# A change to a kernel

A Trainium2 kernel in Tile for eight cores. Each change is traced through the code before it is run; then its result is given, and at the end why.

## The inputs

From the reference program:

~~~python
D_MODEL = 1024
BATCH = 1
SEQ = 512
DEPTH = 2
CHUNK = 64
HEAD_DIM = 64
D_MIX = D_MODEL
FOX_HEADS = 4
FOX_W = FOX_HEADS * HEAD_DIM
QUERY_BLOCK = 128
S5_CH = 256
S5_GROUP = 16
S5_GROUPS = S5_CH // S5_GROUP
S5_STATE = 64
S5_LAM_RE_MAX = -1e-4
RET_HEADS = 4
RET_W = RET_HEADS * HEAD_DIM
SWA_HEADS = 4
SWA_KV_HEADS = 2
SWA_Q_W = SWA_HEADS * HEAD_DIM
SWA_KV_W = SWA_KV_HEADS * HEAD_DIM
SWA_WINDOW = 128
SWA_WIN_CHUNKS = SWA_WINDOW // CHUNK
ROPE_THETA = 10000.0
D_FF = 2816
PLE_DIM = 256
RMS_EPS = 1e-6
IN_SPLITS = (FOX_W, FOX_W, FOX_W, FOX_HEADS, S5_CH, RET_W, RET_W, RET_W, RET_W, SWA_Q_W, SWA_KV_W, SWA_KV_W)
D_IN = 3 * FOX_W + FOX_HEADS + S5_CH + 4 * RET_W + SWA_Q_W + 2 * SWA_KV_W
kernel_name = "hybrid_parallel_heads_streaming_encoder"
~~~

The reference program's inputs, by name, type and shape, before any split over the cores:

~~~text
x: bfloat16 [1, 512, 1024]
p: bfloat16 [2, 1, 512, 256]
norm_ff1: bfloat16 [2, 1024]
w1_ff1: bfloat16 [2, 1024, 2816]
w3_ff1: bfloat16 [2, 1024, 2816]
w2_ff1: bfloat16 [2, 2816, 1024]
norm_mix: bfloat16 [2, 1024]
w_in: bfloat16 [2, 1024, 2564]
fox_b_f: bfloat16 [2, 4]
fox_q_gain: bfloat16 [2, 64]
fox_k_gain: bfloat16 [2, 64]
s5_lam_re: bfloat16 [2, 16, 64]
s5_lam_im: bfloat16 [2, 16, 64]
s5_log_dt: bfloat16 [2, 16]
s5_b_re: bfloat16 [2, 16, 64, 16]
s5_b_im: bfloat16 [2, 16, 64, 16]
s5_c_re: bfloat16 [2, 16, 16, 64]
s5_c_im: bfloat16 [2, 16, 16, 64]
s5_d: bfloat16 [2, 256]
s5_w_glu: bfloat16 [2, 256, 256]
s5_b_glu: bfloat16 [2, 256]
swa_q_gain: bfloat16 [2, 64]
swa_k_gain: bfloat16 [2, 64]
swa_sinks: bfloat16 [2, 4]
w_out: bfloat16 [2, 1024, 1024]
norm_ff2: bfloat16 [2, 1024]
w1_ff2: bfloat16 [2, 1024, 2816]
w3_ff2: bfloat16 [2, 1024, 2816]
w2_ff2: bfloat16 [2, 2816, 1024]
norm_ple: bfloat16 [2, 1024]
w_ple_gate: bfloat16 [2, 1024, 1024]
w_ple_proj: bfloat16 [2, 256, 1024]
~~~

## The kernel

This version passes the check below. Parts that the changes do not touch are left out, as marked.

~~~python
import numpy as np
import ml_dtypes
from concourse import mybir
import concourse.bass as bass
BF = mybir.dt.bfloat16
F32 = mybir.dt.float32
F16 = mybir.dt.float16
AF = mybir.ActivationFunctionType
OP = mybir.AluOpType
AX = mybir.AxisListType
CORES = ("core_a", "core_b", "hbm")
GROUPS = [list(range(8))]
NEG = -1.0e30
EPS = 1e-6
FOX, RET, SWA, S5 = 0, 1, 2, 3
TYPE_ROW0 = {FOX: 0, S5: 256, RET: 512, SWA: 768}
def input_shard_spec():
    spec = {}
    for n in ("w1_ff1", "w3_ff1", "w1_ff2", "w3_ff2"):
        spec[n] = (None, None, CORES)
    for n in ("w2_ff1", "w2_ff2"):
        spec[n] = (None, CORES, None)
    for n in ("s5_lam_re", "s5_lam_im", "s5_log_dt", "s5_b_re", "s5_b_im", "s5_c_re", "s5_c_im", "s5_d"):
        spec[n] = (None, CORES)
    return spec
def _shared_consts():
# ... lines 27 to 32 left out
    for m in range(128):
        if m % 64 < 32:
            perm[m + 32, m] = -1.0
        else:
            perm[m - 32, m] = 1.0
    q = np.arange(128)[:, None]
    j = np.arange(128)[None, :]
    maskc = np.where(j <= q, 0.0, NEG)
    caus = np.where(q <= j, 1.0, 0.0)
    qc = np.arange(128)[:, None] // 64
    kc = (np.arange(256)[None, :] - 128) // 64
    maska = np.where((kc <= qc) & (kc >= qc - 1), 0.0, NEG)
    z = np.zeros((128, 4, 224))
# ... lines 46 to 50 left out
C_ID, C_ONES, C_BO, C_PERM, C_MASKC, C_CAUS, C_MASKA, C_Z = 0, 128, 256, 384, 512, 640, 768, 1024
C_LEN = 1024 + 896
def _rope_tab():
    inv = 1.0 / (10000.0 ** (np.arange(0, 64, 2, dtype=np.float64) / 64))
    ang = np.arange(512, dtype=np.float64)[None, :] * inv[:, None]
    return np.cos(ang), np.sin(ang)
def _rope12():
    c, s = _rope_tab()
    out = np.zeros((128, 2, 512))
    for o in (0, 32, 64, 96):
        out[o:o + 32, 0] = c
        out[o:o + 32, 1] = s
    return out.astype(np.float16)
def _rope_ret():
    c, s = _rope_tab()
    t = np.arange(512, dtype=np.float64)[None, :]
    res = np.zeros((4, 128, 2, 512))
    for h in range(4):
        lg = np.log1p(-np.exp2(-5.0 - h))
        for blk, f in ((0, np.exp(lg * t)), (64, np.exp(-lg * t) * 0.125)):
            for o in (0, 32):
                res[h, blk + o:blk + o + 32, 0] = c * f
                res[h, blk + o:blk + o + 32, 1] = s * f
    return res.astype(ml_dtypes.bfloat16)
def kernel(tc, ins, outs):
    nc = tc.nc
    out = outs[0]
    V, A, P, T = nc.vector, nc.scalar, nc.gpsimd, nc.tensor
    cst_d = nc.inline_tensor(_shared_consts(), name="cst_d")
    rope12_d = nc.inline_tensor(_rope12(), name="rope12_d")
    ropeR_d = nc.inline_tensor(_rope_ret(), name="ropeR_d")
    pid = nc.sync.partition_id()
    with (
        tc.sbuf_pool(name="per", bufs=1) as per,
        tc.sbuf_pool(name="wk", bufs=2) as wk,
        tc.sbuf_pool(name="sm", bufs=2) as sm,
        tc.psum_pool(name="psu", bufs=2) as psu,
        tc.psum_pool(name="psd", bufs=2) as psd,
        tc.psum_pool(name="psa", bufs=4) as psa,
    ):
        def pt(shape, dt, name):
            return per.tile(shape, dt, name=name)
        def bank(pool, name, dt=F32, n=512):
            t = pool.tile([128, n], dt, name=name, tag="bank")
            return t
        NOSYNC = mybir.DependencyInfo(mybir.DependencyClass.NoSync, mybir.DependencyReason.DATA)
        act_mark = [None]
        act_all = []
        def act(*args, **kw):
            i = A.activation(*args, **kw)
            if act_mark[0] is not None:
                tc.add_manual_dep(i.ins, act_mark[0].ins.name, NOSYNC, reason="act table order")
            act_all.append(i)
            return i
        def act_table(name):
            i = A.preload_act_table_set(name)
            for j in act_all:
                tc.add_manual_dep(i.ins, j.ins.name, NOSYNC, reason="act table order")
            act_all.clear()
            act_mark[0] = i
# ... lines 111 to 114 left out
        xt = wk.tile([64, 1024], BF, name="xt", tag="rs12", bufs=1)
        nc.sync.dma_start(
            out=xt[:], in_=ins["x"][0].rearrange("(a s) d -> a s d", a=2)[:, bass.ds(pid * 32, 32), :])
        ident = cst[:, C_ID:C_ID + 128]
# ... lines 119 to 123 left out
        maska = cst[:, C_MASKA:C_MASKA + 256]
        id16 = pt([128, 128], F16, "id16")
        V.tensor_copy(id16[:], ident)
        loads = []
        eng_i = [0]
        def wload(dst, src, gate=3):
            i = nc.sync.dma_start(out=dst, in_=src)
            if gate and len(loads) >= gate:
                tc.add_manual_dep(i.ins, loads[-gate].ins.name,
                                  mybir.DependencyInfo(mybir.DependencyClass.Sync, mybir.DependencyReason.DATA),
                                  reason="pace loads")
            loads.append(i)
            return i
        FW = {}
        def load_ffn(l, w, gate=3):
            n = "ff%d" % w
            w1 = wk.tile([128, 8, 352], BF, name="w1_%d_%d" % (l, w), tag="w1", bufs=2)
            w3 = wk.tile([128, 8, 352], BF, name="w3_%d_%d" % (l, w), tag="w3", bufs=2)
            w2 = wk.tile([128, 3, 1024], BF, name="w2_%d_%d" % (l, w), tag="w2", bufs=2)
# ... lines 143 to 152 left out
        MW = {}
        h_ = pid // 2
        kv_ = pid // 4
        def load_mix(l):
            wi = ins["w_in"][l].rearrange("(k p) f -> p k f", p=128)
            w12 = wk.tile([128, 8, 384], BF, name="w12_%d" % l, tag="w12", bufs=1)
            wv = wk.tile([128, 8, 130], BF, name="wv_%d" % l, tag="wv", bufs=1)
# ... lines 160 to 169 left out
            wg = wk.tile([128, 8, 256], BF, name="wg_%d" % l, tag="wg", bufs=1)
# ... lines 171 to 173 left out
        OW = {}
        def load_out(l):
            glu = wk.tile([128, 2, 256], BF, name="glu_%d" % l, tag="glu", bufs=1)
            wload(glu[:], ins["s5_w_glu"][l].rearrange("(k p) f -> p k f", p=128))
            wo = wk.tile([128, 8, 1024], BF, name="wo_%d" % l, tag="wo", bufs=1)
            so = ins["w_out"][l].rearrange("(k p) f -> p k f", p=128)
            for k in range(8):
                wload(wo[:, k], so[:, k])
            OW[l] = (glu, wo)
        PW = {}
        def load_ple(l):
            wpg = wk.tile([128, 8, 1024], BF, name="wpg_%d" % l, tag="wpg", bufs=1)
            so = ins["w_ple_gate"][l].rearrange("(k p) f -> p k f", p=128)
            for k in range(8):
                wload(wpg[:, k], so[:, k])
            wpp = wk.tile([128, 2, 1024], BF, name="wpp_%d" % l, tag="wpp", bufs=1)
            wload(wpp[:], ins["w_ple_proj"][l].rearrange("(k p) f -> p k f", p=128))
            PW[l] = (wpg, wpp)
        load_ffn(0, 1, gate=0)
        rows = pt([128, 128], BF, "rows")
        V.memset(rows[:], 0.0)
        for i, n in enumerate(("norm_mix", "norm_ff2", "norm_ple")):
            nc.sync.dma_start(out=rows[16 * i:16 * i + 16, :], in_=ins[n][:, :].rearrange("l (k p) -> (l k) p", p=128))
        for i, n in enumerate(("fox_q_gain", "fox_k_gain", "swa_q_gain", "swa_k_gain")):
            nc.sync.dma_start(out=rows[64 + 2 * (i // 2):66 + 2 * (i // 2), 64 * (i % 2):64 * (i % 2) + 64], in_=ins[n][:, :])
        nc.sync.dma_start(out=rows[72:76, 0:64], in_=ins["s5_lam_re"].rearrange("l g p -> (l g) p"))
        nc.sync.dma_start(out=rows[76:80, 0:64], in_=ins["s5_lam_im"].rearrange("l g p -> (l g) p"))
        ldt = pt([4, 1], BF, "ldt")
        nc.sync.dma_start(out=ldt[:], in_=ins["s5_log_dt"].rearrange("l (g o) -> (l g) o", o=1))
        nc.sync.dma_start(out=cst[:, 384:C_LEN], in_=cst_d[:, 384:C_LEN])
        nc.sync.dma_start(out=rows[68:72, :], in_=ins["s5_b_glu"][:, :].rearrange("l (k p) -> (l k) p", p=128))
        rope12 = pt([128, 2, 512], F16, "rope12")
        nc.sync.dma_start(out=rope12[:], in_=rope12_d[:, :, :])
        ropeR = pt([128, 2, 512], BF, "ropeR")
        nc.sync.dma_start(out=ropeR[:], in_=ropeR_d[bass.ds(h_, 1)].rearrange("o p a f -> (o p) a f"))
        sinkb = pt([128, 2], BF, "sinkb")
        bfb = pt([128, 2], BF, "bfb")
        for t_, n in ((sinkb, "swa_sinks"), (bfb, "fox_b_f")):
            for l in range(2):
                nc.sync.dma_start(out=t_[:, l:l + 1], in_=ins[n][l:l + 1, bass.ds(h_, 1)].to_broadcast([128, 1]))
        dcol = pt([128, 2], BF, "dcol")
        V.memset(dcol[:], 0.0)
        s5u = pt([128, 4, 16], BF, "s5u")
        s5w = pt([128, 4, 16], BF, "s5w")
        nc.sync.dma_start(out=s5u[0:64], in_=ins["s5_b_re"].rearrange("l g p c -> p (l g) c"))
        nc.sync.dma_start(out=s5u[64:128], in_=ins["s5_b_im"].rearrange("l g p c -> p (l g) c"))
        cn1 = pt([128, 2, 128], BF, "cn1")
        cn2 = pt([128, 2, 128], BF, "cn2")
        V.memset(cn1[:], 0.0)
        V.memset(cn2[:], 0.0)
        nc.sync.dma_start(out=cn1[96:128, :, 0:64], in_=ins["s5_c_re"].rearrange("l g c p -> (g c) l p"))
        nc.sync.dma_start(out=cn1[96:128, :, 64:128], in_=ins["s5_c_im"].rearrange("l g c p -> (g c) l p"))
        nc.sync.dma_start(out=dcol[96:128, :], in_=ins["s5_d"].rearrange("l c -> c l"))
        load_mix(0)
        load_out(0)
        load_ffn(0, 2)
        ptk = []
        for l in range(2):
            t = pt([64, 256], BF, "ptk%d" % l)
            nc.sync.dma_start(
                out=t[:], in_=ins["p"][l, 0].rearrange("(a s) d -> a s d", a=2)[:, bass.ds(pid * 32, 32), :])
            ptk.append(t)
# ... lines 236 to 247 left out
        H = [pt([128, 8, 32], F32, "hA"), pt([128, 8, 32], F32, "hB")]
        px = bank(psu, "px", BF, 1024)
        for k in range(8):
            T.transpose(px[:, k * 64:(k + 1) * 64], xt[:, k * 128:(k + 1) * 128], ident[0:64, 0:64])
        for a in range(2):
            V.tensor_copy(H[a][:], px[:, 0:512].rearrange("p (k a t) -> p a k t", k=8, a=2)[:, a])
        p1 = bank(psd, "prow1", BF, 1024)
        T.transpose(p1[:, 0:16], rows1[:], ident[0:16, 0:16])
        gf1 = pt([128, 16], F32, "gf1")
        V.tensor_copy(gf1[:], p1[:, 0:16])
        colf = pt([128, 128], F32, "colf")
        gcol = pt([128, 4], F32, "gcol")
        nbglu = pt([128, 4], F32, "nbglu")
        sinkf = pt([128, 2], F32, "sinkf")
        bff = pt([128, 2], F32, "bff")
        def small_params():
            V.tensor_copy(rows[96:100, :], ldt[:].to_broadcast([4, 128]))
            prow = bank(psa, "prow", BF, 1024)
            T.transpose(prow[:, 0:128], rows[:], ident)
            V.tensor_copy(colf[:], prow[:, 0:128])
            V.tensor_copy(colf[64:128, 72:80], colf[0:64, 72:80])
            V.tensor_copy(gcol[:], colf[:, 64:68])
            V.tensor_scalar_mul(gcol[0:64], colf[0:64, 64:68], 0.125)
            V.tensor_scalar_mul(nbglu[:], colf[:, 68:72], -1.0)
        def gain(which, l):
            if which == 0:
                return gf1[:, l * 8:l * 8 + 8]
            o = (which - 1) * 16 + l * 8
            return colf[:, o:o + 8]
        def exch(dst, src, rep=None, rea=None, stream=None):
            kw = dict(repeat=rep) if rep else dict(rearrange=rea)
            with tc.collective(replica_groups=GROUPS, shared_outs=[dst], sems=1, stream=stream) as cc:
                (recv,) = cc.sems
                inc = cc.remote_dma_broadcast_einops(dst, src, remote_sem=recv, **kw)
                cc.wait_inc(recv, inc, acquire=[dst])
        def norm(a, which, l, name):
            h = H[a]
            g = gain(which, l)
            sq = sm.tile([128, 8, 32], BF, name="sq", tag="sq")
            V.tensor_tensor(sq[:], h[:], h[:], op=OP.mult)
            ps = bank(psd, "pnorm")
            for k in range(8):
                T.matmul(ps[:, 0:32], lhsT=ones, rhs=sq[:, k, :], start=k == 0, stop=k == 7)
            hg = sm.tile([128, 8, 32], F32, name="hg", tag="hg")
            V.tensor_tensor(hg[:], h[:], g.unsqueeze(2).to_broadcast([128, 8, 32]), op=OP.mult)
            ln = sm.tile([128, 32], F32, name="ln", tag="ln%d" % a)
            act(ln[:], ps[:, 0:32], AF.Ln, bias=epsc[:])
            rs = sm.tile([128, 32], F32, name="rs", tag="rs%d" % a)
            act(rs[:], ln[:], AF.Exp, scale=-0.5)
            xn = sm.tile([128, 8, 32], F16, name="xn", tag="xn%d" % a)
            V.tensor_tensor(xn[:], hg[:], rs[:].unsqueeze(1).to_broadcast([128, 8, 32]), op=OP.mult)
            return xn
        def gather(a, xn):
            X = wk.tile([128, 8, 8, 32], F16, name="X", tag="X%d" % a, bufs=1)
            exch(X[:], xn[:], rep="R p k t -> S p R k t", stream=a)
            return X
        def sigmoid_r(dst, src, n, scale=-1.0, bias=None, tag="sg"):
            e = wk.tile([128, 512], F32, name="sge", tag="sge")
            if bias is None:
                act(e[:, 0:n], src, AF.Exp, scale=scale)
            else:
                for (o, m, b) in bias:
                    act(e[:, o:o + m], src[:, o:o + m], AF.Exp, scale=scale, bias=b)
            V.tensor_scalar(e[:, 0:n], e[:, 0:n], 1.0e18, 1.0, op0=OP.min, op1=OP.add)
            act(e[:, 0:n], e[:, 0:n], AF.Ln)
            act(dst, e[:, 0:n], AF.Exp, scale=-1.0)
        def ffn_up(a, l, w, X):
            w1, w3, w2 = FW[l, w]
            g = wk.tile([128, 3, 256], F16, name="g", tag="g%d" % a, bufs=1)
            for m in range(3):
                sz = 128 if m < 2 else 96
                ps = bank(psu, "pup")
                for i, ww in ((0, w1), (1, w3)):
                    for k in range(8):
                        T.matmul(ps[0:sz, i * 256:(i + 1) * 256], lhsT=ww[:, k, m * 128:m * 128 + sz],
                                 rhs=X[:, :, k, :], start=k == 0, stop=k == 7)
                r = wk.tile([128, 256], F32, name="sgr", tag="sgr")
                sigmoid_r_p(r[0:sz], ps[0:sz, 0:256], sz)
                V.tensor_tensor(r[0:sz], ps[0:sz, 0:256], r[0:sz], op=OP.mult)
                V.tensor_tensor(g[0:sz, m], ps[0:sz, 256:512], r[0:sz], op=OP.mult)
            return g
        def sigmoid_r_p(dst, src, sz):
            e = wk.tile([128, 256], F32, name="sge", tag="sgeP")
            act(e[0:sz], src, AF.Exp, scale=-1.0)
            V.tensor_scalar(e[0:sz], e[0:sz], 1.0e18, 1.0, op0=OP.min, op1=OP.add)
            act(e[0:sz], e[0:sz], AF.Ln)
            act(dst, e[0:sz], AF.Exp, scale=-1.0)
        def ffn_down(a, l, w, g):
            w1, w3, w2 = FW[l, w]
            src = wk.tile([128, 8, 8, 32], F16, name="src", tag="src%d" % a, bufs=1)
            for mm in range(4):
                ps = bank(psd, "pdn")
                for i in range(2):
                    m = mm * 2 + i
                    for k in range(3):
                        sz = 128 if k < 2 else 96
                        T.matmul(ps[:, i * 256:(i + 1) * 256], lhsT=w2[0:sz, k, m * 128:(m + 1) * 128],
                                 rhs=g[0:sz, k, :], start=k == 0, stop=k == 2)
                o = src[:, :, mm * 2:mm * 2 + 2, :].rearrange("p s m t -> p m s t")
                i_ = ps[:].rearrange("p (m s t) -> p m s t", m=2, s=8)
                if mm != 2:
                    act(o, i_, AF.Copy)
                else:
                    V.tensor_copy(o, i_)
            rcv = wk.tile([128, 8, 256], F16, name="rcv", tag="rcv%d" % a, bufs=1)
            exch(rcv[:], src[:].rearrange("p s m t -> p s (m t)"), rea="R p S f -> S p R f", stream=a)
            ps = bank(psd, "psum")
            for r in range(8):
                T.matmul(ps[:, 0:256], lhsT=id16[:], rhs=rcv[:, r, :], start=r == 0, stop=r == 7)
            h = H[a][:].rearrange("p k t -> p (k t)")
            V.scalar_tensor_tensor(h, ps[:, 0:256], 0.5, h, op0=OP.mult, op1=OP.add)
        QF = [pt([66, 256], F16, "QF%d" % a) for a in range(2)]
        QA = [pt([64, 256], F16, "QA%d" % a) for a in range(2)]
        RQ = [pt([64, 256], BF, "RQ%d" % a) for a in range(2)]
        KF = pt([66, 512], F16, "KF")
        KA = pt([64, 512], F16, "KA")
        RK = pt([64, 512], BF, "RK")
        VV = pt([128, 4, 128], F16, "VV")
        c01 = pt([128, 1], F32, "c01")
        def mixer_init():
            for a in range(2):
                V.memset(QF[a][64:66, :], 64.0)
            V.memset(c01[:], 1.0 / 64)
            V.memset(c01[0:1], 0.0)
            V.tensor_copy(sinkf[:], sinkb[:])
            V.tensor_copy(bff[:], bfb[:])
        TAB = {}
        mag = pt([128, 4], F32, "mag")
        s5s = pt([128, 24, 4], F32, "s5s")
        BW, CW, DW = {}, {}, {}
        def s5_scalars():
            s = lambda i: s5s[:, i, :]
            lre, th, dt, k, r, ab = s(0), s(1), s(2), s(3), s(4), s(5)
            lim = colf[:, 76:80]
            act(dt, colf[:, 96:100], AF.Exp)
            V.tensor_scalar_min(lre, colf[:, 72:76], -1e-4)
            V.tensor_tensor(th, lim, dt, op=OP.mult)
            V.tensor_tensor(s(6), lre, dt, op=OP.mult)
            act(mag[:], s(6), AF.Exp)
            MG = 12582912.0
            V.tensor_scalar(k, th, float(1.0 / (2 * np.pi)), MG, op0=OP.mult, op1=OP.add)
            V.tensor_scalar_add(k, k, -MG)
            c1 = 6.28125
            c2 = float(2 * np.pi - 6.28125)
            V.scalar_tensor_tensor(r, k, -c1, th, op0=OP.mult, op1=OP.add)
            V.scalar_tensor_tensor(r, k, -c2, r, op0=OP.mult, op1=OP.add)
            V.tensor_scalar(ab, r, -1.0, None, op0=OP.mult)
            V.tensor_tensor(ab, ab, r, op=OP.max)
            sh, ch, c, sn = s(7), s(8), s(9), s(10)
            act_table("trig_and_small")
            act(sh, r, AF.Sin, scale=0.5)
            act(ch, ab, AF.Sin, scale=-0.5, bias=hpi[:])
            V.scalar_tensor_tensor(s(11), sh, -2.0, sh, op0=OP.mult, op1=OP.mult)
            V.tensor_scalar_add(c, s(11), 1.0)
            V.scalar_tensor_tensor(sn, sh, 2.0, ch, op0=OP.mult, op1=OP.mult)
            V.tensor_tensor(s(12), mag[:], s(11), op=OP.mult)
            V.scalar_tensor_tensor(s(12), mag[:], -1.0, s(12), op0=OP.add, op1=OP.add)
            V.tensor_tensor(s(13), mag[:], sn, op=OP.mult)
            V.tensor_tensor(s(14), lre, lre, op=OP.mult)
            V.tensor_tensor(s(15), lim, lim, op=OP.mult)
            V.tensor_tensor(s(14), s(14), s(15), op=OP.add)
            V.reciprocal(s(14), s(14))
            V.tensor_tensor(s(16), s(12), lre, op=OP.mult)
            V.tensor_tensor(s(17), s(13), lim, op=OP.mult)
            V.tensor_tensor(s(16), s(16), s(17), op=OP.add)
            V.tensor_tensor(s(16), s(16), s(14), op=OP.mult)
            V.tensor_tensor(s(17), s(13), lre, op=OP.mult)
            V.tensor_tensor(s(18), s(12), lim, op=OP.mult)
            V.tensor_tensor(s(17), s(17), s(18), op=OP.subtract)
            V.tensor_tensor(s(17), s(17), s(14), op=OP.mult)
            V.tensor_scalar_mul(s(18), s(16), -1.0)
            V.memset(s5s[0:64, 19, 0:1], -1.0)
            V.memset(s5s[64:128, 19, 0:1], 1.0)
            V.memset(s5s[0:64, 19, 1:2], 1.0)
            V.memset(s5s[64:128, 19, 1:2], -1.0)
        CT = pt([128, 4, 512], F16, "CT")
        ST = pt([128, 4, 512], F16, "ST")
        base = {}
        def s5_base():
            s = lambda i: s5s[:, i, :]
            c_, s_ = s(20), s(21)
            t1 = sm.tile([128, 4, 16], F32, name="tb1", tag="tb1", bufs=1)
            t2 = sm.tile([128, 4, 16], F32, name="tb2", tag="tb2", bufs=1)
            for nm, w in (("b", 16), ("a", 32)):
                C = pt([128, 4, w], F32, "tc_" + nm)
                S = pt([128, 4, w], F32, "ts_" + nm)
                base[nm] = (C, S)
                if nm == "b":
                    V.tensor_copy(c_, s(9))
                    V.tensor_copy(s_, s(10))
                V.memset(C[:, :, 0:1], 1.0)
                V.memset(S[:, :, 0:1], 0.0)
                n = 1
                while n < w:
                    cb = c_.unsqueeze(2).to_broadcast([128, 4, n])
                    sb = s_.unsqueeze(2).to_broadcast([128, 4, n])
                    V.tensor_tensor(t1[:, :, 0:n], C[:, :, 0:n], cb, op=OP.mult)
                    V.tensor_tensor(t2[:, :, 0:n], S[:, :, 0:n], sb, op=OP.mult)
                    V.tensor_tensor(C[:, :, n:2 * n], t1[:, :, 0:n], t2[:, :, 0:n], op=OP.subtract)
                    V.tensor_tensor(t1[:, :, 0:n], S[:, :, 0:n], cb, op=OP.mult)
                    V.tensor_tensor(t2[:, :, 0:n], C[:, :, 0:n], sb, op=OP.mult)
                    V.tensor_tensor(S[:, :, n:2 * n], t1[:, :, 0:n], t2[:, :, 0:n], op=OP.add)
                    V.tensor_tensor(s(22), c_, s_, op=OP.mult)
                    V.tensor_tensor(s(23), s_, s_, op=OP.mult)
                    V.tensor_tensor(c_, c_, c_, op=OP.mult)
                    V.tensor_tensor(c_, c_, s(23), op=OP.subtract)
                    V.tensor_scalar_mul(s_, s(22), 2.0)
                    n *= 2
        def s5_tables(l):
            for lg in (2 * l, 2 * l + 1):
                cb, sb = (x[:, lg, :].unsqueeze(1).to_broadcast([128, 32, 16]) for x in base["b"])
                ca, sa = (x[:, lg, :].unsqueeze(2).to_broadcast([128, 32, 16]) for x in base["a"])
                for out_, x0, y0, x1, y1, op in ((CT, ca, cb, sa, sb, OP.subtract), (ST, sa, cb, ca, sb, OP.add)):
                    t1 = wk.tile([128, 32, 16], F32, name="tt1", tag="rt1", bufs=1)
                    t2 = wk.tile([128, 32, 16], F32, name="tt2", tag="rt2", bufs=1)
                    V.tensor_tensor(t1[:], x0, y0, op=OP.mult)
                    V.tensor_tensor(t2[:], x1, y1, op=OP.mult)
                    V.tensor_tensor(out_[:, lg, :].rearrange("p (a b) -> p a b", a=32), t1[:], t2[:], op=op)
        def s5_weights():
            sgn, nsgn = s5s[:, 19, 0:1], s5s[:, 19, 1:2]
            U, W = s5u, s5w
            V.tensor_copy(W[0:64], U[64:128])
            V.tensor_copy(W[64:128], U[0:64])
            V.tensor_scalar(W[:], W[:], sgn, None, op0=OP.mult)
            V.tensor_copy(cn2[96:128, :, 0:64], cn1[96:128, :, 64:128])
            V.tensor_copy(cn2[96:128, :, 64:128], cn1[96:128, :, 0:64])
            for l in range(2):
                for g in range(2):
                    lg = 2 * l + g
                    kre, kim, nkre = (s5s[:, i, lg:lg + 1] for i in (16, 17, 18))
                    for nm, (x0, c0, x1, c1) in (("b", (U, kre, W, kim)), ("s", (W, nkre, U, kim))):
                        tmp = wk.tile([128, 16], F32, name="btmp", tag="btmp")
                        pad = wk.tile([128, 128], BF, name="bpad", tag="bpad")
                        V.memset(pad[:], 0.0)
                        V.tensor_scalar(tmp[:], x0[:, lg], c0, None, op0=OP.mult)
                        V.scalar_tensor_tensor(pad[:, 96 + 16 * g:112 + 16 * g], x1[:, lg], c1, tmp[:], op0=OP.mult, op1=OP.add)
                        ps = bank(psa, "pbw", BF, 1024)
                        T.transpose(ps[:, 0:128], pad[:], ident)
                        w = pt([128, 128], BF, "BW%s_%d" % (nm, lg))
                        V.tensor_copy(w[:], ps[:, 0:128])
                        BW[nm, lg] = w
                ps = bank(psa, "pcw", BF, 1024)
                T.transpose(ps[:, 0:128], cn1[:, l], ident)
                T.transpose(ps[:, 128:256], cn2[:, l], ident)
                for g in range(2):
                    lg = 2 * l + g
                    w1 = pt([128, 128], BF, "CW1_%d" % lg)
                    w2 = pt([128, 128], BF, "CW2_%d" % lg)
                    V.memset(w1[:], 0.0)
                    V.memset(w2[:], 0.0)
                    o = 96 + 16 * g
                    V.tensor_scalar(w1[:, o:o + 16], ps[:, o:o + 16], nsgn, None, op0=OP.mult)
                    V.tensor_scalar_mul(w2[:, o:o + 16], ps[:, 128 + o:128 + o + 16], -1.0)
                    CW[lg] = (w1, w2)
                df = pt([128, 1], F32, "df%d" % l)
                V.tensor_copy(df[:], dcol[:, l:l + 1])
                dw = pt([128, 128], BF, "DW%d" % l)
                V.tensor_scalar(dw[:], ident, df[:], None, op0=OP.mult)
                DW[l] = dw
        s5carry = {}
        def mix_stage(a, l, X):
# ... lines 509 to 523 left out
            fa = sm.tile([2, 256], F32, name="fa", tag="fa", bufs=1)
            fm = sm.tile([2, 256], F32, name="fm", tag="fm", bufs=1)
# ... lines 526 to 531 left out
            G = sm.tile([2, 256], F32, name="G", tag="G")
            init = 0.0 if a == 0 else s5carry[l, "f"][:, 255:256]
            V.tensor_tensor_scan(G[:], onec[0:2].to_broadcast([2, 256]), fa[:], init, op0=OP.mult, op1=OP.subtract)
            s5carry[l, "f"] = G
            fh = sm.tile([2, 256], F16, name="fh", tag="fh", bufs=1)
            V.tensor_scalar(fh[:], G[:], c01[0:2], None, op0=OP.mult)
            V.scalar_tensor_tensor(KF[64:66, t0:t0 + 256], G[:], 1.0 / 64, fh[:], op0=OP.mult, op1=OP.subtract)
            sq = wk.tile([128, 512], F16, name="sq12", tag="sq12", bufs=1)
            act(sq[:], p12[:], AF.Square, scale=0.25)
            zb = wk.tile([128, 256], F16, name="zb", tag="zb")
            act(zb[:], p12[:, 256:512], AF.Copy, scale=gcol[:, 2 + l:3 + l])
            pn = bank(psa, "pn12")
            T.matmul(pn[:], lhsT=bo, rhs=sq[:], start=True, stop=True)
            rs = wk.tile([128, 512], F32, name="rs12", tag="rs12", bufs=1)
# ... lines 546 to 552 left out
            t1 = wk.tile([128, 256], F32, name="rt1", tag="rt1", bufs=1)
            t2 = wk.tile([128, 256], F32, name="rt2", tag="rt2", bufs=1)
# ... lines 555 to 559 left out
            vt = wk.tile([128, 256], F16, name="vt", tag="vt")
            act(vt[:], pv[:, 0:256], AF.Copy)
            pvt = bank(psa, "pvt", F16, 1024)
            for i in range(2):
                T.transpose(pvt[:, i * 128:(i + 1) * 128], vt[:, i * 128:(i + 1) * 128], id16[:])
            act(VV[:, 2 * a:2 * a + 2, :].rearrange("p a b -> p (a b)"), pvt[:, 0:256], AF.Copy)
            mo = wk.tile([128, 256], F16, name="mo", tag="mo%d" % a, bufs=1)
            tl = []
            for i in range(2):
                qi = 2 * a + i
                tl.append((i, 0, qi + 1, [((qi) * 128, maskc)]))
            attend(a, tl, QF[a], KF, None, mo, FOX)
            tl = []
            for i in range(2):
# ... lines 574 to 577 left out
            z3 = wk.tile([128, 256], BF, name="z3", tag="z3", bufs=1)
            act(z3[:], p3[:, 0:256], AF.Copy)
            pr3 = bank(psa, "pr3")
            T.matmul(pr3[:, 0:256], lhsT=perm, rhs=z3[:], start=True, stop=True)
            u1 = wk.tile([128, 256], BF, name="u1", tag="u1", bufs=1)
            u2 = wk.tile([128, 256], BF, name="u2", tag="u2", bufs=1)
# ... lines 584 to 588 left out
            prt = wk.tile([128, 4, 256], BF, name="prt", tag="prt", bufs=1)
            for J in range(nj):
                q0 = 128 if J == 2 * a + 1 else 0
                psr = bank(psa, "psr")
                T.matmul(psr[:, q0:256], lhsT=RK[:, J * 128:(J + 1) * 128], rhs=RQ[a][:, q0:256], start=True, stop=True)
                if J >= 2 * a:
                    V.tensor_tensor(prt[:, J, q0:q0 + 128], psr[:, q0:q0 + 128], caus, op=OP.mult)
                    if q0 == 0:
                        act(prt[:, J, 128:256], psr[:, 128:256], AF.Copy)
                else:
                    act(prt[:, J, :], psr[:, 0:256], AF.Copy)
            po = bank(psa, "por")
            for J in range(nj):
                q0 = 128 if J == 2 * a + 1 else 0
                T.matmul(po[:, q0:256], lhsT=VV[:, J, :], rhs=prt[:, J, q0:256], start=J == 0, stop=J == nj - 1)
            act(mo[32:64, :], po[32:64, 0:256], AF.Copy)
            parts = []
            for g in range(2):
                lg = 2 * l + g
                cs = CT[:, lg, t0:t0 + 256]
                sn = ST[:, lg, t0:t0 + 256]
                pb = bank(psa, "pb")
                T.matmul(pb[:, 0:256], lhsT=BW["b", lg][:], rhs=vt[:], start=True, stop=True)
                T.matmul(pb[:, 256:512], lhsT=BW["s", lg][:], rhs=vt[:], start=True, stop=True)
                w1 = wk.tile([128, 256], F32, name="w1s", tag="w1s")
                w2 = wk.tile([128, 256], F32, name="w2s", tag="w2s", bufs=1)
                V.tensor_tensor(w1[:], pb[:, 0:256], cs, op=OP.mult)
                V.tensor_tensor(w2[:], pb[:, 256:512], sn, op=OP.mult)
                V.tensor_tensor(w1[:], w1[:], w2[:], op=OP.add)
                wsc = wk.tile([128, 256], F32, name="wsc", tag="wsc%d" % g)
                init = 0.0 if a == 0 else s5carry[l, g][:, 255:256]
                V.tensor_tensor_scan(wsc[:], mag[:, lg:lg + 1].to_broadcast([128, 256]), w1[:], init, op0=OP.mult, op1=OP.add)
                s5carry[l, g] = wsc
                wc = wk.tile([128, 256], BF, name="wc", tag="wc%d" % g, bufs=1)
                ws = wk.tile([128, 256], BF, name="ws", tag="ws%d" % g, bufs=1)
                V.tensor_tensor(wc[:], wsc[:], cs, op=OP.mult)
                V.tensor_tensor(ws[:], wsc[:], sn, op=OP.mult)
                parts.append((wc, ws, CW[lg]))
            py = bank(psa, "py")
            T.matmul(py[:, 0:256], lhsT=DW[l][:], rhs=vt[:], start=True, stop=False)
            for g, (wc, ws, (c1, c2)) in enumerate(parts):
                T.matmul(py[:, 0:256], lhsT=c1[:], rhs=wc[:], start=False, stop=False)
                T.matmul(py[:, 0:256], lhsT=c2[:], rhs=ws[:], start=False, stop=g == 1)
            act(mo[96:128, :].bitcast(BF), py[96:128, 0:256], AF.Copy)
            rm = wk.tile([128, 8, 32], F16, name="rm", tag="rm%d" % a, bufs=1)
            exch(rm[:], mo[:].rearrange("p (s t) -> p s t", s=8), rea="R p S f -> S p R f", stream=a)
            return rm
        def attend(a, tl, Q, K, sink, mo, typ):
            tot = sum(n for _, _, n, _ in tl) * 128
            one = tot <= 512
            p = wk.tile([128, 896], F16, name="pp", tag="pp")
            l_ = sm.tile([128, 4], F32, name="l_", tag="l_")
            nm = sm.tile([128, 2], F32, name="nm", tag="nm")
            ps = bank(psa, "psc") if one else None
            o = 0
            offs = []
            for i, j0, n, masks in tl:
                nk = n * 128
                if one:
                    v = ps[:, o:o + nk]
                else:
                    ps = bank(psa, "psc")
                    v = ps[:, 0:nk]
                T.matmul(v, lhsT=Q[:, i * 128:(i + 1) * 128], rhs=K[:, j0 * 128:j0 * 128 + nk], start=True, stop=False)
                for m, (mo_, mk) in enumerate(masks):
                    T.matmul(v[:, mo_:], lhsT=ident, rhs=mk, start=False, stop=m == len(masks) - 1)
                c = nm[:, i:i + 1]
                if sink is None:
                    V.tensor_reduce(c, v, axis=AX.X, op=OP.max, negate=True)
                else:
                    V.tensor_reduce(c, v, axis=AX.X, op=OP.max)
                    V.tensor_scalar(c, c, sink, -1.0, op0=OP.max, op1=OP.mult)
                act(p[:, o:o + nk], v, AF.Exp, bias=c, accum_out=l_[:, i:i + 1])
                if sink is not None:
                    act(l_[:, 2 + i:3 + i], sink, AF.Exp, bias=c)
                offs.append(o)
                o += nk
            if sink is not None:
                V.tensor_tensor(l_[:, 0:2], l_[:, 0:2], l_[:, 2:4], op=OP.add)
            V.reciprocal(l_[:, 0:2], l_[:, 0:2])
            ptp = bank(psa, "ptp", F16, 1024)
            pT = wk.tile([128, 896], F16, name="pT", tag="pT")
            po = bank(psa, "po")
            for (i, j0, n, masks), o in zip(tl, offs):
                nk = n * 128
                V.tensor_scalar(p[:, o:o + nk], p[:, o:o + nk], l_[:, i:i + 1], None, op0=OP.mult)
                for m in range(n):
                    T.transpose(ptp[:, o + m * 128:o + (m + 1) * 128], p[:, o + m * 128:o + (m + 1) * 128], id16[:])
                if typ == FOX and i == 0:
                    V.tensor_copy(pT[:, o:o + nk], ptp[:, o:o + nk])
                else:
                    act(pT[:, o:o + nk], ptp[:, o:o + nk], AF.Copy)
                for m in range(n):
                    T.matmul(po[:, i * 128:(i + 1) * 128], lhsT=VV[:, j0 + m, :], rhs=pT[:, o + m * 128:o + (m + 1) * 128], start=m == 0, stop=m == n - 1)
            r0 = 32 * typ
            V.tensor_copy(mo[r0:r0 + 32, :], po[r0:r0 + 32, 0:256])
        def post_stage(a, l, rm, xn):
            glu, wo = OW[l]
            w12, wv, wg = MW[l]
            pk = bank(psa, "pk")
            for n, t in enumerate((FOX, S5, RET, SWA)):
                for q in range(2):
                    o = (n * 2 + q) * 32
                    for r in range(4):
                        x0 = C_Z + t * 224 + 96 - 32 * r
                        T.matmul(pk[:, o:o + 32], lhsT=cst[:, x0:x0 + 128], rhs=(rm[:, 4 * q + r, :].bitcast(BF) if t == S5 else rm[:, 4 * q + r, :]), start=r == 0, stop=r == 3)
            mb = wk.tile([128, 8, 32], F16, name="mb", tag="mb%d" % a, bufs=1)
            mb5 = wk.tile([128, 2, 32], BF, name="mb5", tag="mb5%d" % a, bufs=1)
            act(mb[:, 0:2].rearrange("p a b -> p (a b)"), pk[:, 0:64], AF.Copy)
            act(mb[:, 6:8].rearrange("p a b -> p (a b)"), pk[:, 192:256], AF.Copy)
            sr = wk.tile([128, 128], F32, name="sr", tag="sr%d" % a, bufs=1)
            V.tensor_copy(sr[:], pk[:, 64:192])
            x5 = sr[:, 0:64]
            yr = sr[:, 64:128]
            pg = bank(psa, "pg")
            for q in range(2):
                for k in range(8):
                    T.matmul(pg[:, q * 32:(q + 1) * 32], lhsT=wg[:, k, q * 128:(q + 1) * 128], rhs=xn[:, k, :], start=k == 0, stop=k == 7)
            sq = sm.tile([128, 64], BF, name="sqr", tag="sqr")
            V.tensor_tensor(sq[:], yr, yr, op=OP.mult)
            pn = bank(psa, "pnr")
            T.matmul(pn[:, 0:64], lhsT=bo, rhs=sq[:], start=True, stop=True)
            rr = sm.tile([128, 64], F32, name="rr", tag="rr")
            act(rr[:], pn[:, 0:64], AF.Ln, bias=epsc[:])
            act(rr[:], rr[:], AF.Exp, scale=-0.5)
            sg = sm.tile([128, 64], F32, name="sgm", tag="sgm")
            sigmoid_r(sg[:], pg[:, 0:64], 64)
            V.tensor_tensor(sg[:], pg[:, 0:64], sg[:], op=OP.mult)
            V.tensor_tensor(rr[:], rr[:], yr, op=OP.mult)
            V.tensor_tensor(mb[:, 4:6].rearrange("p a b -> p (a b)"), rr[:], sg[:], op=OP.mult)
            u = sm.tile([128, 64], F32, name="gu", tag="gu")
            V.tensor_tensor(u[:], x5, x5, op=OP.mult)
            V.tensor_scalar(u[:], u[:], 0.044715, 1.0, op0=OP.mult, op1=OP.add)
            V.tensor_tensor(u[:], u[:], x5, op=OP.mult)
            gg = sm.tile([128, 64], F32, name="gg", tag="gg")
            sigmoid_r(gg[:], u[:], 64, scale=-2.0 * float(np.sqrt(2.0 / np.pi)))
            V.tensor_tensor(gg[:], gg[:], x5, op=OP.mult)
            gb = sm.tile([128, 2, 32], BF, name="gb", tag="gb")
            V.tensor_copy(gb[:].rearrange("p a b -> p (a b)"), gg[:])
            pl = bank(psa, "pl")
            for m in range(2):
                for k in range(2):
                    T.matmul(pl[:, m * 32:(m + 1) * 32], lhsT=glu[:, k, m * 128:(m + 1) * 128], rhs=gb[:, k, :], start=k == 0, stop=k == 1)
            sl = sm.tile([128, 64], F32, name="sl", tag="sl")
            sigmoid_r(sl[:], pl[:, 0:64], 64, bias=[(0, 32, nbglu[:, 2 * l:2 * l + 1]), (32, 32, nbglu[:, 2 * l + 1:2 * l + 2])])
            V.tensor_tensor(mb5[:].rearrange("p a b -> p (a b)"), gg[:], sl[:], op=OP.mult)
            pw = bank(psd, "pw")
            for m in range(8):
                for n, k in enumerate((0, 1, 6, 7, 4, 5, 2, 3)):
                    T.matmul(pw[:, m * 32:(m + 1) * 32], lhsT=wo[:, k, m * 128:(m + 1) * 128], rhs=(mb5[:, k - 2, :] if k in (2, 3) else mb[:, k, :]), start=n == 0, stop=n == 7)
            h = H[a][:].rearrange("p k t -> p (k t)")
            V.tensor_tensor(h, h, pw[:, 0:256], op=OP.add)
        PP = {}
        def ple_proj(l):
            wpg, wpp = PW[l]
            pp_ = bank(psa, "ptp2", BF, 1024)
            for k in range(2):
                T.transpose(pp_[:, k * 64:(k + 1) * 64], ptk[l][:, k * 128:(k + 1) * 128], ident[0:64, 0:64])
            pT = sm.tile([128, 128], BF, name="ppT", tag="ppT")
            act(pT[:], pp_[:, 0:128], AF.Copy)
            po = bank(psa, "ppo")
            for m in range(8):
                for k in range(2):
                    T.matmul(po[:, m * 64:(m + 1) * 64], lhsT=wpp[:, k, m * 128:(m + 1) * 128], rhs=pT[:, k * 64:(k + 1) * 64], start=k == 0, stop=k == 1)
            pj = wk.tile([128, 8, 64], F32, name="pj%d" % l, tag="pj", bufs=1)
            act(pj[:].rearrange("p a b -> p (a b)"), po[:], AF.Copy)
            PP[l] = pj
        def ple_stage(a, l, xn):
            wpg, wpp = PW[l]
            pg = bank(psd, "ppg")
            for m in range(8):
                for k in range(8):
                    T.matmul(pg[:, m * 32:(m + 1) * 32], lhsT=wpg[:, k, m * 128:(m + 1) * 128], rhs=xn[:, k, :], start=k == 0, stop=k == 7)
            s = wk.tile([128, 256], F32, name="pls", tag="pls", bufs=1)
            sigmoid_r(s[:], pg[:, 0:256], 256)
            s3 = s[:].rearrange("p (k t) -> p k t", k=8)
            V.tensor_tensor(s3, s3, PP[l][:, :, a * 32:(a + 1) * 32], op=OP.mult)
            V.tensor_tensor(H[a][:], H[a][:], s3, op=OP.add)
        def final(a):
            hb = sm.tile([128, 8, 32], BF, name="hb", tag="hb%d" % a)
            V.tensor_copy(hb[:], H[a][:])
            ps = bank(psu, "pfin", BF, 1024)
            for k in range(8):
                T.transpose(ps[0:32, k * 128:(k + 1) * 128], hb[:, k, :], ident)
            ot = wk.tile([32, 1024], BF, name="ot", tag="sge")
            act(ot[:, 0:512], ps[0:32, 0:512], AF.Copy)
            V.tensor_copy(ot[:, 512:1024], ps[0:32, 512:1024])
            oa = wk.tile([32, 8, 1024], BF, name="oa", tag=("wo", "wpg")[a], bufs=1)
            exch(oa[:], ot[:], rep="R p f -> S p R f", stream=a)
            (nc.sync if a == 0 else nc.scalar).dma_start(
                out=out[0, a * 256:(a + 1) * 256, :].rearrange("(r t) d -> t r d", t=32), in_=oa[:])
        act_table("natural_log_exp_and_others")
        X = [None, None]
        xs = [None, None]
        rms = [None, None]
        def seg_in(a, l, w):
            X[a] = gather(a, norm(a, 0 if w == 1 else 2, l, "f"))
        def seg_ffn(a, l, w):
            ffn_down(a, l, w, ffn_up(a, l, w, X[a]))
        def seg_mixin(a, l):
            xs[a] = norm(a, 1, l, "mx")
            X[a] = gather(a, xs[a])
        def seg_mix(a, l):
            rms[a] = mix_stage(a, l, X[a])
        def seg_post(a, l):
            post_stage(a, l, rms[a], xs[a])
        def seg_ple(a, l):
            ple_stage(a, l, norm(a, 3, l, "pl"))
        seg_in(0, 0, 1)
        seg_in(1, 0, 1)
        small_params()
        s5_scalars()
        act_table("natural_log_exp_and_others")
        mixer_init()
        s5_base()
        seg_ffn(0, 0, 1)
        s5_tables(0)
        s5_weights()
        seg_mixin(0, 0)
        seg_ffn(1, 0, 1)
        seg_mixin(1, 0)
        seg_mix(0, 0)
        seg_post(0, 0)
        seg_in(0, 0, 2)
        seg_mix(1, 0)
        ple_proj(0)
        seg_ffn(0, 0, 2)
        seg_post(1, 0)
        seg_in(1, 0, 2)
        seg_ple(0, 0)
        seg_in(0, 1, 1)
        s5_tables(1)
        seg_ffn(1, 0, 2)
        seg_ffn(0, 1, 1)
        seg_ple(1, 0)
        seg_in(1, 1, 1)
        seg_mixin(0, 1)
        seg_ffn(1, 1, 1)
        seg_mixin(1, 1)
        seg_mix(0, 1)
        seg_post(0, 1)
        seg_in(0, 1, 2)
        seg_mix(1, 1)
        ple_proj(1)
        seg_ffn(0, 1, 2)
        seg_post(1, 1)
        seg_in(1, 1, 2)
        seg_ple(0, 1)
        seg_ffn(1, 1, 2)
        seg_ple(1, 1)
        for a in range(2):
            final(a)
~~~

## The check

Each version is built for the chip and then run in the instruction-level simulator with its race detector on. The run must end, and the outputs must be finite and agree with the reference within bounds. A version can fail by a data race, a semaphore race, a deadlock, NaN or inf, wrong values, a read of memory that it has not written, or a refusal by the build. The simulator fills memory that was never written with NaN and refuses most reads of bytes that still belong to an earlier tile. Tile gives a tile its slot at its first write; tiles of one tag take their slots in the order in which the code first writes them, while other ready work may be reordered; a deadlock over slots is found when the kernel is built.

## Change 1, to the kernel above

~~~diff
--- before.py
+++ after.py
@@ -276,10 +276,9 @@
             return colf[:, o:o + 8]
         def exch(dst, src, rep=None, rea=None, stream=None):
             kw = dict(repeat=rep) if rep else dict(rearrange=rea)
-            with tc.collective(replica_groups=GROUPS, shared_outs=[dst], sems=1, stream=stream) as cc:
-                (recv,) = cc.sems
-                inc = cc.remote_dma_broadcast_einops(dst, src, remote_sem=recv, **kw)
-                cc.wait_inc(recv, inc, acquire=[dst])
+            recv = csems.pop(0)
+            inc = cc.remote_dma_broadcast_einops(dst, src, remote_sem=recv, **kw)
+            cc.wait_inc(recv, inc, acquire=[dst])
         def norm(a, which, l, name):
             h = H[a]
             g = gain(which, l)
@@ -298,7 +297,7 @@
             V.tensor_tensor(xn[:], hg[:], rs[:].unsqueeze(1).to_broadcast([128, 8, 32]), op=OP.mult)
             return xn
         def gather(a, xn):
-            X = wk.tile([128, 8, 8, 32], F16, name="X", tag="X%d" % a, bufs=1)
+            X = XB[a]
             exch(X[:], xn[:], rep="R p k t -> S p R k t", stream=a)
             return X
         def sigmoid_r(dst, src, n, scale=-1.0, bias=None, tag="sg"):
@@ -349,7 +348,7 @@
                     act(o, i_, AF.Copy)
                 else:
                     V.tensor_copy(o, i_)
-            rcv = wk.tile([128, 8, 256], F16, name="rcv", tag="rcv%d" % a, bufs=1)
+            rcv = RB[a]
             exch(rcv[:], src[:].rearrange("p s m t -> p s (m t)"), rea="R p S f -> S p R f", stream=a)
             ps = bank(psd, "psum")
             for r in range(8):
@@ -630,7 +629,7 @@
                 T.matmul(py[:, 0:256], lhsT=c1[:], rhs=wc[:], start=False, stop=False)
                 T.matmul(py[:, 0:256], lhsT=c2[:], rhs=ws[:], start=False, stop=g == 1)
             act(mo[96:128, :].bitcast(BF), py[96:128, 0:256], AF.Copy)
-            rm = wk.tile([128, 8, 32], F16, name="rm", tag="rm%d" % a, bufs=1)
+            rm = MB[a]
             exch(rm[:], mo[:].rearrange("p (s t) -> p s t", s=8), rea="R p S f -> S p R f", stream=a)
             return rm
         def attend(a, tl, Q, K, sink, mo, typ):
@@ -770,71 +769,83 @@
             ps = bank(psu, "pfin", BF, 1024)
             for k in range(8):
                 T.transpose(ps[0:32, k * 128:(k + 1) * 128], hb[:, k, :], ident)
-            ot = wk.tile([32, 1024], BF, name="ot", tag="sge")
-            act(ot[:, 0:512], ps[0:32, 0:512], AF.Copy)
-            V.tensor_copy(ot[:, 512:1024], ps[0:32, 512:1024])
-            oa = wk.tile([32, 8, 1024], BF, name="oa", tag=("wo", "wpg")[a], bufs=1)
-            exch(oa[:], ot[:], rep="R p f -> S p R f", stream=a)
-            (nc.sync if a == 0 else nc.scalar).dma_start(
-                out=out[0, a * 256:(a + 1) * 256, :].rearrange("(r t) d -> t r d", t=32), in_=oa[:])
-        act_table("natural_log_exp_and_others")
-        X = [None, None]
-        xs = [None, None]
-        rms = [None, None]
-        def seg_in(a, l, w):
-            X[a] = gather(a, norm(a, 0 if w == 1 else 2, l, "f"))
-        def seg_ffn(a, l, w):
-            ffn_down(a, l, w, ffn_up(a, l, w, X[a]))
-        def seg_mixin(a, l):
-            xs[a] = norm(a, 1, l, "mx")
-            X[a] = gather(a, xs[a])
-        def seg_mix(a, l):
-            rms[a] = mix_stage(a, l, X[a])
-        def seg_post(a, l):
-            post_stage(a, l, rms[a], xs[a])
-        def seg_ple(a, l):
-            ple_stage(a, l, norm(a, 3, l, "pl"))
-        seg_in(0, 0, 1)
-        seg_in(1, 0, 1)
-        small_params()
-        s5_scalars()
-        act_table("natural_log_exp_and_others")
-        mixer_init()
-        s5_base()
-        seg_ffn(0, 0, 1)
-        s5_tables(0)
-        s5_weights()
-        seg_mixin(0, 0)
-        seg_ffn(1, 0, 1)
-        seg_mixin(1, 0)
-        seg_mix(0, 0)
-        seg_post(0, 0)
-        seg_in(0, 0, 2)
-        seg_mix(1, 0)
-        ple_proj(0)
-        seg_ffn(0, 0, 2)
-        seg_post(1, 0)
-        seg_in(1, 0, 2)
-        seg_ple(0, 0)
-        seg_in(0, 1, 1)
-        s5_tables(1)
-        seg_ffn(1, 0, 2)
-        seg_ffn(0, 1, 1)
-        seg_ple(1, 0)
-        seg_in(1, 1, 1)
-        seg_mixin(0, 1)
-        seg_ffn(1, 1, 1)
-        seg_mixin(1, 1)
-        seg_mix(0, 1)
-        seg_post(0, 1)
-        seg_in(0, 1, 2)
-        seg_mix(1, 1)
-        ple_proj(1)
-        seg_ffn(0, 1, 2)
-        seg_post(1, 1)
-        seg_in(1, 1, 2)
-        seg_ple(0, 1)
-        seg_ffn(1, 1, 2)
-        seg_ple(1, 1)
-        for a in range(2):
-            final(a)
+            ot = wk.tile([128, 256], BF, name="ot", tag="sgeP")
+            for c in range(4):
+                if c % 2:
+                    V.tensor_copy(ot[32 * c:32 * c + 32, :], ps[0:32, c * 256:(c + 1) * 256])
+                else:
+                    act(ot[32 * c:32 * c + 32, :], ps[0:32, c * 256:(c + 1) * 256], AF.Copy)
+            oa = RB[a][:].bitcast(BF)
+            exch(oa, ot[:], rep="R p f -> S p R f", stream=a)
+            for c in range(4):
+                (nc.sync if c % 2 == 0 else nc.scalar).dma_start(
+                    out=out[0, a * 256:(a + 1) * 256, c * 256:(c + 1) * 256].rearrange("(r t) d -> t r d", t=32),
+                    in_=oa[32 * c:32 * c + 32])
+        XB = [pt([128, 8, 8, 32], F16, "XB%d" % a) for a in range(2)]
+        RB = [pt([128, 8, 256], F16, "RB%d" % a) for a in range(2)]
+        MB = [pt([128, 8, 32], F16, "MB%d" % a) for a in range(2)]
+        NX = 26
+        bufs_ = [t[:] for t in XB + RB + MB]
+        with tc.collective(replica_groups=GROUPS, shared_outs=bufs_, sems=NX) as cc:
+            csems = list(cc.sems)
+            act_table("natural_log_exp_and_others")
+            X = [None, None]
+            xs = [None, None]
+            rms = [None, None]
+            def seg_in(a, l, w):
+                X[a] = gather(a, norm(a, 0 if w == 1 else 2, l, "f"))
+            def seg_ffn(a, l, w):
+                ffn_down(a, l, w, ffn_up(a, l, w, X[a]))
+            def seg_mixin(a, l):
+                xs[a] = norm(a, 1, l, "mx")
+                X[a] = gather(a, xs[a])
+            def seg_mix(a, l):
+                rms[a] = mix_stage(a, l, X[a])
+            def seg_post(a, l):
+                post_stage(a, l, rms[a], xs[a])
+            def seg_ple(a, l):
+                ple_stage(a, l, norm(a, 3, l, "pl"))
+            seg_in(0, 0, 1)
+            seg_in(1, 0, 1)
+            small_params()
+            s5_scalars()
+            act_table("natural_log_exp_and_others")
+            mixer_init()
+            s5_base()
+            seg_ffn(0, 0, 1)
+            s5_tables(0)
+            s5_weights()
+            seg_mixin(0, 0)
+            seg_ffn(1, 0, 1)
+            seg_mixin(1, 0)
+            seg_mix(0, 0)
+            seg_post(0, 0)
+            seg_in(0, 0, 2)
+            seg_mix(1, 0)
+            ple_proj(0)
+            seg_ffn(0, 0, 2)
+            seg_post(1, 0)
+            seg_in(1, 0, 2)
+            seg_ple(0, 0)
+            seg_in(0, 1, 1)
+            s5_tables(1)
+            seg_ffn(1, 0, 2)
+            seg_ffn(0, 1, 1)
+            seg_ple(1, 0)
+            seg_in(1, 1, 1)
+            seg_mixin(0, 1)
+            seg_ffn(1, 1, 1)
+            seg_mixin(1, 1)
+            seg_mix(0, 1)
+            seg_post(0, 1)
+            seg_in(0, 1, 2)
+            seg_mix(1, 1)
+            ple_proj(1)
+            seg_ffn(0, 1, 2)
+            seg_post(1, 1)
+            seg_in(1, 1, 2)
+            seg_ple(0, 1)
+            seg_ffn(1, 1, 2)
+            seg_ple(1, 1)
+            for a in range(2):
+                final(a)
~~~

### Trace

1. Hunks in order.
 - `exch`: the per-call `tc.collective(... shared_outs=[dst], sems=1, stream=stream)` is removed. Each call pops one semaphore from `csems`, then sends and waits on an outer `cc`.
 - `gather`: `X` becomes the persistent `XB[a]`, [128,8,8,32] F16.
 - `ffn_down`: `rcv` becomes `RB[a]`, [128,8,256] F16.
 - `mix_stage`: `rm` becomes `MB[a]`, [128,8,32] F16.
 - `final`: `ot` becomes [128,256] BF under tag `sgeP`, filled in four blocks of 32 partitions. `oa` becomes `RB[a][:].bitcast(BF)`, and the store is four DMAs.
 - Tail: six buffers, `NX = 26`, and one collective around all segments.

2. Names. `cc`, `csems`, `XB`, `RB` and `MB` are locals of `kernel` bound after the helpers are defined but before the first segment call, `seg_in(0, 0, 1)`. The closures resolve them by then.

3. Semaphore count. Per stream and layer the exchanges are: gather for ff1, ffn_down, gather for the mixer, mix, gather for ff2, ffn_down. That is 6. Two streams by two layers give 24, and two finals give 26, so `csems.pop(0)` ends with an empty list. All cores trace the same order, so the k-th exchange uses the same entry everywhere. No semaphore serves two exchanges, so one wait cannot be met by another exchange's increments. Tile's 27 plus 26 is well under the 256 per core.

4. Space. `XB` is 8*8*32*2 = 4096 bytes per partition, `RB` 4096 and `MB` 512, each with two copies. These equal the tags `X0/X1`, `rcv0/rcv1` and `rm0/rm1` at `bufs=1` that they replace. Tag `sgeP` holds 256 F32 = 1024 bytes, and the new `ot` needs 512. `oa` leaves tags `wo` and `wpg`, whose weights already take 8*1024*2 = 16384 bytes. Growth is nil.

5. Operands in `final`. For c = 0, `act` copies `ps[0:32, 0:256]` to `ot[0:32]`; for c = 1 Vector copies `ps[0:32, 256:512]` to `ot[32:64]`; c = 3 goes to `ot[96:128]` from columns 768:1024. All starts are quadrant starts with one tensor input each. Scalar and Vector read the same PSUM bank; Tile's bank tracking serializes them. The whole of `ot` is written before the send. `oa[32*c:32*c+32]` is [32,8,256], which matches `out[...]` rearranged to t=32, r=8, d=256. Block c lands in columns c*256 onward, so the values are right. The bitcast F16 to BF keeps the element size. Whether `acquire` accepts a bitcast view of a registered buffer is not shown.

6. What went with the removed block. Each exchange formerly opened its own collective naming `shared_outs=[dst]`. The collective's ready signals, which peers wait for, told the senders that this receiver's `dst` was free. Now they come once, for all six buffers, at the outer `with`. After that a peer's write into a reused buffer must be ordered after the receiver's last reads by some other message. `wait_inc(recv, inc, acquire=[dst])` orders arrival before local reads, which is the opposite direction. The question for each buffer is therefore: before peer P writes S's buffer again, has P received something that S sent after S's last read?

7. `XB[a]`. First trip: `seg_in(0,0,1)` fills `XB[0]`. On S, `ffn_up` reads all of it into `g` (three m blocks), and every slice of `src` is a sum over all k of `g`. S's send into P's `RB[0]` therefore follows every read of X. P sums all eight `rcv[:, r, :]` into H, then runs norm, then sends the mixer gather. That second write to S's `XB[0]` follows S's reads.
 Middle trip: the mixer gather is read in `mix_stage` (the projection lines are left out). `mo` is sent to all, and P's next gather follows `post_stage`, which reads all eight `rm[:, 4*q + r, :]`. On the printed consumers this is ordered.
 Last trip: `seg_in(a,1,2)` follows the mix exchange in the same way. `XB` closes, subject to those unprinted lines.

8. `MB[a]`. It is written twice, in layers 0 and 1. S reads `rm` in `post_stage`, updates H, and sends the ff2 gather from norm of that H. P's layer 1 mix consumes later gathers from all cores. Ordered by that gather.

9. `RB[a]` between FFNs. S reads `rcv` in the `psum` matmuls: `T.matmul(ps[:, 0:256], lhsT=id16[:], rhs=rcv[:, r, :], ...)`. The result goes to H, then norm, then a gather to all. P's next `ffn_down` multiplies `g`, which `ffn_up` made from X gathered from all, so its send follows S's read. This holds from ff1 to ff2 in a layer, and from ff2 of layer 0 through `seg_ple(0,0)` and `seg_in(0,1,1)`.

10. `RB[a]` from the last FFN to `final`. The sequence for stream 0 is `seg_ffn(0,1,2)`, `seg_ple(0,1)`, `final(0)`; for stream 1 it is `seg_ffn(1,1,2)`, `seg_ple(1,1)`, `final(1)`. `seg_ple` has no exchange: `norm` is local, and `ple_stage` uses `wpg`, `PP[l]` and `H`. So the gather that protected `RB` in step 9 is missing.
 On P: the wait on the last R exchange passes, then psum, ple, `hb`, `ot`, and `exch(oa, ot[:], ...)` writes slot R = P of `RB[1]` on every core, S included. P needs only S's `src` to get there, and S sends `src` before S's own receive and before S's `psum` matmuls read `RB[1]`. If S is late, say because another core's part has not arrived at S, P's 32-token output replaces `RB[1][:, P, :]` before S's matmul r = P reads it.

11. Could the other stream order it? For `RB[1]`, the remaining exchange is `final(0)`. Its send on S depends on H[0], not on `RB[1]`. Only engine order on S could put it after the psum matmuls of stream 1. But `final(0)`'s transposes need `H[0]`, which is ready after `seg_ple(0,1)`, while psum(1) waits on a receive; ready work may be moved ahead of it. Even then P's `final(1)` send would have to follow P's wait of `final(0)`, and no data ties them: `oa` is `RB[1]`, not `RB[0]`.
 For `RB[0]`, the stream 1 gather and ffn_down run in between. For `RB[1]` no line orders the pair.

12. Source side. `src`, `mo` and `xn` are tiles with ordinary tags, and their rewrite follows the send's local read under Tile's tracking. The local `oa` store waits on `acquire`. `RB[a]` is rewritten on the sender only after its own reads. What is missing is remote only.

13. Weighing. Counts, shapes, space and the X, M and mid-kernel R reuse hold. The fault met first is a remote write into `RB[1]` by `final` that nothing orders after the receiver's last `psum` reads. A race detector flags it whether or not the values are damaged in that run. Residual doubt lies in schedule order that may happen to close it and in builder checks on the wide collective. The forecast is a data race.

Verdict before the run: it fails with a data race (chance of passing: 21 in 100).

### Result

The version failed with a data race.

~~~text
concourse.bass_interp.WorkerRaceCondition: Worker process crashed during simulation: 1 (exit code 1), 2 (exit code 1), 3 (exit code 1), 4 (exit code 1), 5 (exit code 1), 6 (exit code 1), 7 (exit code 1), 8 (exit code 1)
Worker 1 raised bass_rust.RaceCondition: Multi-core race on RB1_328: prior op issued by core 0, current op issued by core 6 (detected on core 0)
WRITE(RB1_328) without proper synchronization with prior op READ(RB1_328) which is core 0 PE instruction #3650, but this WRITE is only synchronized with core 0 PE instructions through #3636.
Prior Instruction I-3688 :  PE Matmult out=[dt.float32@psum_3681_set:[[512, 128], [1, 256]]] in=[dt.float16@RB1_328_set+1536:[[2048, 128], [1, 256]], dt.float16@id16_120_set:[[128, 128], [1, 128]]] start_tensor_calc=False stop_tensor_calc=False tile_size=(128, 128) tile_position=(0, 0) ldweights=False  layer=timed_kernel
Current Instruction I-3821 :  PL RemoteDMABroadcastHostgenTriggerAnt wait:S[DVE_88]>=641 out=[dt.bfloat16@RB1_328_set:[[2048, 128], [1, 2048]]] in=[dt.bfloat16@ot_3816_set:[[256, 128], [1, 256]]] contiguous_bytes=512 remote_sem=126 remote_sem_name=collective_25_88 local_sem_update=SyncUpdate(sync_type='semaphore', id=140, ant_name='DMAHOSTGEN2_88', update_mode='sem-add-imm', update_value=16, update_reg=None) src_stride_d=0 src_stride_i=262144 src_stride_j=0 dst_stride_s=512 dst_stride_i=262144 dst_stride_j=0 dim_i=128 dim_j=1 dst_shared=False cce=0 cce_dtype=0 replica_group_size=8 port_peer_on [cut]
Prior Instruction Traceback:
File "kernel.py", line 848, in kernel
seg_ffn(1, 1, 2)
File "kernel.py", line 798, in seg_ffn
ffn_down(a, l, w, ffn_up(a, l, w, X[a]))
File "kernel.py", line 355, in ffn_down
T.matmul(ps[:, 0:256], lhsT=id16[:], rhs=rcv[:, r, :], start=r == 0, stop=r == 7)
~~~

## Trying a fix

Step 10 found it: core 6's `final(1)` send writes `RB1`, while core 0's PE read #3650, offset 1536 = 6 * 256, is the `psum` matmul with r = 6. The write is synchronized with core 0's PE only through #3636.

~~~diff
--- before.py
+++ after.py
@@ -776,5 +776,5 @@
                 else:
                     act(ot[32 * c:32 * c + 32, :], ps[0:32, c * 256:(c + 1) * 256], AF.Copy)
-            oa = RB[a][:].bitcast(BF)
+            oa = XB[a][:].rearrange("p s k t -> p s (k t)").bitcast(BF)
             exch(oa, ot[:], rep="R p f -> S p R f", stream=a)
             for c in range(4):
~~~

`XB[a]` is last read by the last `ffn_up`, before the `src` send that every peer's `psum` needs, and `final` follows that sum through H. Both streams are therefore ordered with no new exchange. The view is still [128, 8, 256] at 4096 bytes per partition; space and the 26 semaphores are unchanged. Remaining risks are the rearranged view as a registered destination and a fault in `final` that the race hid; both look small. Chance of passing: 88 in 100.

The patched version passed the check.

The run confirms that the patched version builds and passes with both output exchanges moved to `XB[a]`; it was not run on a chip. The patch cures the fault: every peer's last `src` follows the reads of `XB[a]` in `ffn_up`. It adds no exchange or space and keeps the outer collective, giving up only the choice of `RB[a]` for the output. By the same reasoning a separate output buffer, named in `shared_outs` and written once, would also be ordered, at 4096 bytes per partition for each stream; that was not run, and whether SBUF has the room is not shown.

## Why change 1 failed

The deciding rule is what `wait_inc` does: with `acquire=[dst]` this core's later reads and writes of `dst` wait for the count, and a peer's next push is not held back. In the original kernel each exchange opened its own collective, and `oa` was a separate tile, so the output never landed in the buffer that `ffn_down` sums.

On a chip the harm is real though timing-dependent (not run): a late receiver would sum a peer's output, since engines synchronize only through semaphores and none covers this pair.

The trace in hindsight. Step 10 decided it, and step 7's order for `XB` is what the patched version rests on.

Step 6's purpose for the ready signals was an inference, since the inside of the collective is not printed. Step 7 rested partly on the left-out lines of `mix_stage`; the passing run bears it out as far as the check reaches. Step 5's doubt about `acquire` on a bitcast view is settled by the patched version, which passed with such a view. Step 11's doubt about stream 1 is settled: engine order did not close `RB[1]`. `RB[0]` was not tested alone, because the message names only `RB[1]`'s buffer and the patch moves both streams.

To carry over. When per-exchange collectives become one outer collective over reused buffers, check for every push into a buffer already in use that something orders it after the receiver's last read. Here that is a message which the receiver sent after that read and which reached the sender, directly or through other cores; a stage with no exchange, such as `seg_ple`, supplies none.
